# A change to a kernel

A Trainium2 kernel in raw Bass. Each change is traced through the code before it is run; then its result is given, and at the end why.

## The inputs

From the reference program:

~~~python
D_MODEL = 1024
BATCH = 1
SEQ = 256
DEPTH = 2
D_FF = 3 * D_MODEL
FFN_CONV = 3
N_BRANCH = 3
LRU_WIDTH = D_MODEL // 2
LRU_BLOCKS = 8
LRU_BLOCK_DIM = LRU_WIDTH // LRU_BLOCKS
LRU_CONV = 4
LRU_C = 8.0
DIFF_HEADS = 4
DIFF_HEAD_DIM = D_MODEL // 16
DIFF_WIDTH = DIFF_HEADS * 2 * DIFF_HEAD_DIM
ROT_DIM = DIFF_HEAD_DIM // 4
ROPE_THETA = 500000.0
Q_BLOCK = 128
RWKV_HEAD_DIM = 64
RWKV_WIDTH = D_MODEL // 2
RWKV_HEADS = RWKV_WIDTH // RWKV_HEAD_DIM
DECAY_LORA = 64
AAA_LORA = 64
GATE_LORA = 128
MV_LORA = 32
RWKV_COLS = 3 * RWKV_WIDTH + DECAY_LORA + AAA_LORA + GATE_LORA
NORM_EPS = 1e-6
SUBLN_EPS = 1e-5
GN_EPS = 64e-5
O_LX = N_BRANCH * D_MODEL
O_LY = O_LX + LRU_WIDTH
O_Q = O_LY + LRU_WIDTH
O_K = O_Q + DIFF_WIDTH
O_V = O_K + DIFF_WIDTH
O_RW = O_V + DIFF_WIDTH
IN_COLS = O_RW + RWKV_COLS
kernel_name = "hybrid_rglru_diffattn_rwkv7_adaln_block"
~~~

The reference program's inputs, by name, type and shape:

~~~text
x: float32 [1, 256, 1024]
c: float32 [1, 1024]
positions: int32 [1, 256]
w_mod: float32 [2, 1024, 6144]
b_mod: float32 [2, 6144]
norm1_g: float32 [2, 1024]
norm2_g: float32 [2, 1024]
final_g: float32 [1024]
w_in: float32 [2, 1024, 7424]
w_merge_a: float32 [2, 512, 1024]
w_merge_b: float32 [2, 512, 1024]
w_merge_c: float32 [2, 512, 1024]
w_out: float32 [2, 1024, 1024]
lru_conv_w: float32 [2, 4, 512]
lru_conv_b: float32 [2, 512]
lru_wa: float32 [2, 8, 64, 64]
lru_ba: float32 [2, 8, 64]
lru_wx: float32 [2, 8, 64, 64]
lru_bx: float32 [2, 8, 64]
lru_lambda: float32 [2, 512]
diff_lq1: float32 [2, 64]
diff_lk1: float32 [2, 64]
diff_lq2: float32 [2, 64]
diff_lk2: float32 [2, 64]
diff_subln_g: float32 [2, 128]
rwkv_mu: float32 [2, 1792]
rwkv_w0: float32 [2, 512]
rwkv_w2: float32 [2, 64, 512]
rwkv_a0: float32 [2, 512]
rwkv_a2: float32 [2, 64, 512]
rwkv_g2: float32 [2, 128, 512]
rwkv_kk: float32 [2, 512]
rwkv_ka: float32 [2, 512]
rwkv_rk: float32 [2, 8, 64]
rwkv_lnx_g: float32 [2, 512]
rwkv_lnx_b: float32 [2, 512]
rwkv_v0: float32 [1, 512]
rwkv_v1: float32 [1, 1024, 32]
rwkv_v2: float32 [1, 32, 512]
rwkv_vmu: float32 [1, 32]
ffn_up: float32 [2, 1024, 6144]
ffn_conv_w: float32 [2, 3, 6144]
ffn_conv_b: float32 [2, 6144]
ffn_down: float32 [2, 3072, 1024]
~~~

## The kernel

This version passes the check below. Parts that the changes do not touch are left out, as marked.

~~~python
import math
from contextlib import ExitStack
import numpy as np
import concourse.bass as bass
from concourse import mybir
ALU = mybir.AluOpType
ACT = mybir.ActivationFunctionType
F32 = mybir.dt.float32
F32R = mybir.dt.float32r
I32 = mybir.dt.int32
AX_X = mybir.AxisListType.X
P = 128
# ... lines 13 to 19 left out
CH = 64
NCH = S // CH
# ... lines 22 to 24 left out
FIRST = 16
# ... lines 26 to 124 left out
def trunk_kernel(nc, wmain, wmod, small, v1v2, params, consts, lqk, x_t, positions, y_t):
    ctx = ExitStack()
    with ctx:
# ... lines 128 to 370 left out
                sp.wait_ge(rot_zero, l + 1)
                sp.wait_ge(bank_free[g % 4], EMPTIED[g][g % 4] + 1)
                if b >= 2:
                    sp.wait_ge(qk_ready, 4 * l + b - 1)
                for half in (0, 64):
                    for to, of in ((0, 8), (8, 0)):
                        sp.dma_start(R[half + to:half + to + 8, 12 + 2 * (b % 2):14 + 2 * (b % 2), :],
                                     QK[half + of:half + of + 8, 2 * b:2 * b + 2, :]).then_inc(s_rot[b % 2], 16)
            for l in range(L):
                for g in range(PAIRS * l + (3 if l == 0 else 0), PAIRS * l + 4):
                    pair(g)
                if l:
                    sp.wait_ge(lr_mm, 4 * l)
                    sp.wait_ge(chunk_done, NCHUNK * l)
                else:
                    sp.wait_ge(bd_zero, 1)
                if l == 0:
                    sp.dma_start(lora_weights(l, WL, 1024), small[l, :, 0:1024]).then_inc(s_sw, 16)
                for i in range(2):
                    for par in range(2):
                        at = WA + W * i
                        sp.dma_start(SW[64 * par:64 * par + 64, at:at + W].rearrange("p (j m) -> p j m", j=4)
                                     [:, :, 64 * par:64 * par + 64],
                                     small[l, 64 * par:64 * par + 64, 1024 + 256 * i:1280 + 256 * i]
                                     .rearrange("p (j m) -> p j m", j=4)).then_inc(s_sw, 16)
                if l == 0:
                    for half in (0, 1):
                        rows = slice(64 * half, 64 * half + 64)
                        sp.dma_start(CM[rows, 0:NCOMP - 1, :], consts[rows, AT_MASKS:AT_MASKS + (NCOMP - 1) * P]
                                     .rearrange("p (n s) -> p n s", s=P)[:, :, 64 * half:64 * half + 64]).then_inc(s_masks, 16)
                        sp.dma_start(CM[rows, M_ID, :], consts[rows, 64 * half:64 * half + 64]).then_inc(s_masks, 16)
                if l:
                    sp.wait_ge(pair_done, PAIRS * l)
                    sp.dma_start(V1, v1v2[:, 0:256].rearrange("p (k m) -> p k m", k=KT)).then_inc(s_v12, 16)
                    sp.dma_start(lora_weights(l, WL, 1024), small[l, :, 0:1024]).then_inc(s_sw, 16)
                    sp.dma_start(V2[0:32, :], v1v2[0:32, 256:768]).then_inc(s_v12, 16)
                for k in range(4, UP + 4):
                    pair(PAIRS * l + k)
                    if AT + 4 <= k < AT + 8:
                        rotated_rows(l, k - AT - 4)
                with sp.Fori(1, (PAIRS - UP) // 4) as i:
                    for q in range(4):
                        g0 = PAIRS * l + UP + q
                        sp.wait_ge(lo_ready, i * 8 + (2 * (MLP * l + q) - 6))
                        sp.dma_start(ring[:, g0 % SLOTS, :], wmain[i * 4 + g0]).then_inc(s_w[g0 % SLOTS], 16)
            for j in range(4):
                sp.wait_ge(h_pre, 8 * 4 + 2 * j + 2)
                sp.dma_start(y_t[:, 2 * j:2 * j + 2, :], H[:, 2 * j:2 * j + 2, :]).then_inc(s_out, 16)
            sp.wait_ge(s_out, 64)
        @block.gpsimd
        def _(pool):
            pool.memset(SW[:, WA:WA + 2 * W], 0.0).then_inc(bd_zero, 1)
            pool.memset(sm[:, ONE1:ONE1 + 1], 1.0).then_inc(bd_zero, 1)
            pool.memset(sm[:, EPS6:EPS6 + 1], 1e-6).then_inc(bd_zero, 1)
            pool.memset(sm[:, EPS5:EPS5 + 1], 1e-5).then_inc(bd_zero, 1)
            pool.memset(sm[:, EPSG:EPSG + 1], 64e-5).then_inc(bd_zero, 1)
            pool.memset(ones[:, :], 1.0).then_inc(bd_zero, 1)
            def mod_blocks(a, b):
                for n in range(a, b):
                    if n >= FIRST + 2:
                        pool.wait_ge(mod_used, added(n - 2))
                    pool.dma_start(mring[:, n % 2, :], wmod[mod_row(n)]).then_inc(s_m[n % 2], 16)
            def add_squares(n):
                pool.wait_ge(x_sq, 8 * n + 4)
                pool.tensor_tensor(H[:, 0:2, :], H[:, 0:2, :], H[:, 2:4, :], ALU.add).then_inc(sq_add, 1)
                pool.wait_ge(sq_add, 4 * n - 3)
                pool.tensor_tensor(H[:, 0, :], H[:, 0, :], H[:, 1, :], ALU.add).then_inc(sq_add, 1)
                pool.wait_ge(x_sq, 8 * n + 6)
                pool.tensor_tensor(H[:, 4, :], H[:, 4, :], H[:, 5, :], ALU.add).then_inc(sq_add, 1)
                pool.wait_ge(sq_add, 4 * n - 1)
                pool.tensor_tensor(H[:, 0, :], H[:, 0, :], H[:, 4, :], ALU.add).then_inc(sq_add, 1)
            pool.wait_ge(s_w[2], 16)
            for l in range(L):
                m0 = FIRST + 48 * l
                if l == 0:
                    mod_blocks(m0, m0 + 2)
                    pool.wait_ge(mod_used, added(FIRST - 1))
# ... lines 448 to 460 stand in the diff
                    gf = sm[:, GF:GF + 12].rearrange("p (j c) -> p j c", c=3)[:, :, c]
                    pool.tensor_tensor(GM[c], along(gf, P), over(mat(BLOCKS), 4), ALU.mult).then_inc(gm_ready, 1)
                for n in range(4):
                    p, t = 2 + n // 2, n % 2
                    u = unit_no("merge", p)
                    g, b = PAIRS * l + UNITS[u][2], unit_banks(u)[t]
                    pool.wait_ge(bank_free[b], EMPTIED[g][b] + 1)
                    acc = gate_cols(0, t, p % 2)
                    pool.tensor_tensor(acc, acc, gate_cols(1, t, p % 2), ALU.add).then_inc(mg_ready, 1)
                for b in range(2):
                    pool.wait_ge(bon_biased, 4 * l + 2 * b + 2)
# ... lines 472 to 480 stand in the diff
            A = nc.scalar.activation
            act.wait_ge(s_pr, 16)
            act.wait_ge(bd_zero, 6)
            A(sm[:, CSIL:CSIL + 8], PR[:, 0, COL["cc"]:COL["cc"] + 8], ACT.Tanh, scale=0.5).then_inc(pre_act, 1)
            def squares(n, a=0, b=KT):
                if a == 0:
                    act.preload_act_table_set(LOG_EXP)
                if n == 0:
                    act.wait_ge(s_x, 16)
                for m in range(a, b):
                    if n and m % 2 == 0:
                        act.wait_ge(x_tile, 4 * (n - 1) + m // 2 + 1)
                    elif n:
                        g = PAIRS * ((n - 1) // 2) + (OU if n % 2 else PAIRS - 4) + m // 2
                        at = banks_of(g)[0]
                        act.wait_ge(bank_free[at], EMPTIED[g][at] + 1)
                    A(H[:, m, :], X[:, m, :], ACT.Square).then_inc(x_sq, 1)
                if b < KT:
                    return
                act.wait_ge(x_ss, n + 1)
                A(RT[:, :], ps[:, 4, 0:S], ACT.Ln, bias=sm[:, EPS6:EPS6 + 1], scale=1.0 / D).then_inc(astep, tick(n_astep))
                act.wait_ge(astep, n_astep[0])
                A(RT[:, :], RT[:, :], ACT.Exp, scale=-0.5).then_inc(x_rt, 1)
            def shifts(n, u):
                for m in range(KT):
                    act.wait_ge(h_pre, 8 * n + m + 1)
                    if m == 0:
                        act.wait_ge(mod_ready, u + 1)
                    if n % 2:
                        if m == 0:
                            act.wait_ge(pair_done, PAIRS * (n // 2) + OU)
                        A(HH[:, m, :], H[:, m, :], ACT.Identity, bias=mod[:, u, m:m + 1]).then_inc(hh_ready, 1)
                    else:
                        if n == 0 and m < KT - 1:
                            act.wait_ge(h_used, m + 1)
                        elif n == 0:
                            act.wait_ge(pair_done, 2)
                        A(H[:, m, :], H[:, m, :], ACT.Identity, bias=mod[:, u, m:m + 1]).then_inc(h_ready, 1)
            def evac(l, k, out, func=ACT.Identity, scale=1.0):
                g = PAIRS * l + k
                act.wait_ge(pair_done, g + 1)
                return A(out, duo(g % 4), func, scale=scale).then_inc(bank_free[g % 4], 1)
            for l in range(L):
                squares(2 * l)
                shifts(2 * l, 1 if l == 0 else 7)
                if l == 0:
                    act.wait_ge(pair_done, 2)
                    act.wait_ge(cw_ready, 1)
                    for k in range(2):
                        for m in range(2):
                            i = A(G[:, 2 * k + m, :], duo(k)[:, m, :], ACT.Identity, bias=sm[:, CSH + 2 * k + m:CSH + 2 * k + m + 1])
                        i.then_inc(bank_free[k], 1)
                def input_high():
                    act.wait_ge(h_ready, 8 * (l + 1))
                    A(HG0[:, :, :], H[:, 0:4, :], ACT.Copy).then_inc(hg_ready, 1)
                    A(HG1[:, :, :], H[:, 4:8, :], ACT.Copy).then_inc(hg_ready, 1)
                def half_pairs_high(a, b):
                    for y in range(a, b):
                        k, m = LR + y // 2, y % 2
                        g, far = PAIRS * l + k, k >= split_from(l) + 2
                        if m == 0:
                            act.wait_ge(s_w[g % 4], 16 * (g // 4 + 1))
                        if far and m == 0:
                            act.wait_ge(p_half, (GA - LR) * l + k - 2 - split_from(l) + 1)
                        elif far:
                            act.wait_ge(pair_done, g - 2 + 1)
                        A(half_high(y), ring[:, g % 4, m * D:m * D + D], ACT.Copy).then_inc(ph_ready, 1)
                def next_high(k):
                    if l:
                        half_pairs_high(2 * (k + 2 - LR), 2 * (k + 3 - LR))
                if l:
                    input_high()
                    half_pairs_high(2 * (1 - LR), 2 * (3 - LR))
                    evac(l, 0, G[:, 0:2, :])
                    act.wait_ge(zv_up, 1)
                    A(RT[0:32, :], ps[0:32, 6, 0:S], ACT.Copy).then_inc(zv_up, 1)
                    evac(l, 1, G[:, 2:4, :])
# ... lines 558 to 833 left out
        def _(dve):
# ... lines 835 to 924 left out
                    mod_block(n)
            mod_vector(0)
            beside = [FIRST]
            def mod_beside(n):
                for _ in range(n):
                    mod_block(beside[0])
                    beside[0] += 1
            def norm_gain(gain, u):
                dve.wait_ge(mod_ready, u + 1)
                V.scalar_tensor_tensor(Acol[:, :], mod[:, u, :], 1.0, gain, ALU.add, ALU.mult).then_inc(step, tick(n_step))
            def norm(n, A_, u=None):
                after()
                dve.wait_ge(x_rt, n + 1)
                for m in range(KT):
                    if m == 1 and u is not None:
                        mod_vector(u)
                    V.scalar_tensor_tensor(H[:, m, :], X[:, m, :], A_[:, m:m + 1], RT[:, :], ALU.mult, ALU.mult).then_inc(h_pre, 1)
            def shift(src, dst, n, l, mu, out=None):
                V.tensor_tensor(dst[:, :, 1:S], src[:, :, 0:S - 1], src[:, :, 1:S], ALU.subtract).then_inc(step, tick(n_step))
                V.tensor_scalar(dst[:, :, 0:1], src[:, :, 0:1], -1.0, None, ALU.mult).then_inc(step, tick(n_step))
                after()
                for j in range(n):
                    i = V.scalar_tensor_tensor(dst[:, j, :], dst[:, j, :], col(l, "mu", mu + j), src[:, j, :], ALU.mult, ALU.add)
                    if out is None:
                        i.then_inc(step, tick(n_step))
                    else:
                        i.then_inc(out, 1)
            for l in range(L):
                if l == 0:
                    norm_gain(col(l, "n1g", 0, 8), 0)
                norm(2 * l, Acol, 7 if l else None)
                if l:
                    mod_beside(2)
                if l == 0:
                    for n in range(8, FIRST):
                        mod_block(n)
                    mod_vector(1)
                    dve.wait_ge(mod_ready, 2)
                    two = ring[:, 0:2, :].rearrange("p s f -> p (s f)").rearrange("p (q k o) -> p q k o", q=4, k=KT)
                    for k in range(KT):
                        if k == 0:
                            for g in range(2):
                                dve.wait_ge(s_w[g], 16)
                            V.tensor_scalar(CWA, two[:, :, k, :], mod[:, 1, k:k + 1], None, ALU.mult).then_inc(cw_acc, 1)
                        else:
                            dve.wait_ge(cw_acc, k)
                            V.scalar_tensor_tensor(CWA, two[:, :, k, :], mod[:, 1, k:k + 1], CWA, ALU.mult, ALU.add).then_inc(cw_acc, 1)
                    dve.wait_ge(cw_mm, 1)
                    V.tensor_copy(sm[:, CSH:CSH + 4], ps[:, 5, 0:4]).then_inc(cw_ready, 1)
                def half_pairs_low(a, b):
                    for y in range(a, b):
                        s = (PAIRS * l + LR + y // 2) % 4
                        part = slice(y % 2 * D, y % 2 * D + D)
                        dve.wait_ge(ph_ready, 2 * (GA - LR) * l + 2 * (LR - split_from(l)) + y + 1)
                        V.tensor_tensor(RLO[:, s, part], ring[:, s, part], half_high(y).bitcast(F32), ALU.subtract).then_inc(pl_ready, 1)
                def early_low(k):
                    if l:
                        half_pairs_low(2 * (k - LR), 2 * (k + 1 - LR))
                def input_low():
                    dve.wait_ge(pair_done, PAIRS * l + split_from(l))
                    if l:
                        dve.wait_ge(zv_up, 1)
                    for i, high in enumerate((HG0, HG1)):
                        dve.wait_ge(hg_ready, 2 * l + i + 1)
                        V.tensor_tensor(HGL[:, 4 * i:4 * i + 4, :], H[:, 4 * i:4 * i + 4, :], high[:, :, :].bitcast(F32),
                                        ALU.subtract).then_inc(hgl_ready, 1)
                early_low(1)
                dve.wait_ge(bank_free[(PAIRS * l) % 4], EMPTIED[PAIRS * l][(PAIRS * l) % 4] + 1)
                shift(G[:, 0:2, :], YA[:, 0:2, :], 2, l, 0, lora_z)
                if l:
                    input_low()
                early_low(2)
                if l:
                    dve.wait_ge(zv_up, 2)
                    zv = RT[0:32, :]
                    V.tensor_tensor(YB[0:32, 2, 1:S], zv[:, 0:S - 1], zv[:, 1:S], ALU.subtract).then_inc(step, tick(n_step))
                    V.tensor_scalar(YB[0:32, 2, 0:1], zv[:, 0:1], -1.0, None, ALU.mult).then_inc(step, tick(n_step))
# ... lines 1002 to 1008 stand in the diff
                for k in (1, 2):
                    g = PAIRS * l + k
                    dve.wait_ge(bank_free[g % 4], EMPTIED[g][g % 4] + 1)
                shift(G[:, 2:6, :], K_, 4, l, 2)
                early_low(4)
                after()
                for j in range(4):
                    V.tensor_scalar(KK[:, j, :], K_[:, j, :], col(l, "kk", j), None, ALU.mult).then_inc(kk_raw, 1)
                if l:
                    V.tensor_copy(VF, V_).then_inc(vf_moved, 1)
                early_low(5)
                dve.wait_ge(lora_act, 10 * l + 8)
                V.tensor_scalar(AB[:, :, :], AB[:, :, :], 0.5, 0.5, ALU.mult, ALU.add).then_inc(step, tick(n_step))
                V.tensor_scalar(LD, LD, -0.5 * EM05, -0.5 * EM05, ALU.mult, ALU.add).then_inc(step, tick(n_step))
                after()
                for j in range(4):
                    V.tensor_tensor_scan(CUM[:, j, :], C[:, RESET:RESET + S], LD[:, j, :], 0.0, ALU.mult, ALU.add).then_inc(step, tick(n_step))
                for k in (3, 4):
                    g = PAIRS * l + k
# ... lines 1028 to 1035 stand in the diff
                mids = sm[:, MIDS:MIDS + 16]
                V.tensor_copy(mids, cum4[:, :, CH // 2 - 1]).then_inc(step, tick(n_step))
                after()
                V.tensor_tensor(cum4, cum4, along(mids, CH), ALU.subtract).then_inc(step, tick(n_step))
                after()
                V.tensor_tensor(sm[:, GF:GF + 12].rearrange("p (j c) -> p j c", c=3),
                                cum4.rearrange("p (j c) t -> p j c t", c=NCH)[:, :, 0:3, CH - 1],
                                mids.rearrange("p (j c) -> p j c", c=NCH)[:, :, 1:4], ALU.add).then_inc(cc_ready, 1)
                if l:
                    half_pairs_low(2, 4)
                for j in range(4):
                    V.tensor_scalar(BON[:, j, :], AB[:, j, :], -1.0, col(l, "ka", j), ALU.add, ALU.mult).then_inc(step, tick(n_step))
                after()
                V.scalar_tensor_tensor(K_, BON[:, :, :], 1.0, K_, ALU.add, ALU.mult).then_inc(step, tick(n_step))
                after()
                if l == 0:
                    half_pairs_low(0, 2)
                    input_low()
                    half_pairs_low(2, 4)
                for k in (5, 6):
                    g = PAIRS * l + k
                    dve.wait_ge(bank_free[g % 4], EMPTIED[g][g % 4] + 1)
                if l:
                    dve.wait_ge(vf_moved, 1)
                shift(G[:, 10:14, :], V_, 4, l, 10)
                if l:
                    half_pairs_low(4, 6)
                after()
                for j in range(4):
                    V.scalar_tensor_tensor(BON[:, j, :], R_[:, j, :], col(l, "rk", j), K_[:, j, :], ALU.mult, ALU.mult).then_inc(rk_ready, 1)
                if l:
                    V.tensor_tensor(VF, VF, V_, ALU.subtract).then_inc(step, tick(n_step))
                    dve.wait_ge(zv_up, 7)
                    V.tensor_scalar(LRI, LRI, 0.5, 0.5, ALU.mult, ALU.add).then_inc(step, tick(n_step))
                    after()
                    V.tensor_tensor(LRI, LRI, VF, ALU.mult).then_inc(v_ready, 1)
                    dve.wait_ge(v_ready, 1)
# ... lines 1073 to 1079 stand in the diff
                    V.tensor_scalar(E[:, 2 * b:2 * b + 2, :], duo(4 + b), 1e-24, None, ALU.max).then_inc(kk_max, 1)
                half_pairs_low(7, 8)
                dve.wait_ge(kk_rt, 2 * (l + 1))
                V.tensor_tensor(KK[:, :, :], KK[:, :, :], E[:, :, :], ALU.mult).then_inc(kk_used, 1)
                V.tensor_tensor(LRA, CUM, LD, ALU.subtract).then_inc(cm_ready, 1)
                dve.wait_ge(kk_used, l + 1)
                V.tensor_tensor(AB[:, :, :], AB[:, :, :], KK[:, :, :], ALU.mult).then_inc(step, tick(n_step))
                half_pairs_low(8, 10)
                if l:
                    dve.wait_ge(v_ready, 2)
                dve.wait_ge(bon_mm, l + 1)
                for b in range(2):
                    V.tensor_tensor(BON[:, 2 * b:2 * b + 2, :], duo(6 + b), V_[:, 2 * b:2 * b + 2, :], ALU.mult).then_inc(bon_ready, 1)
                half_pairs_low(10, 12)
                dve.wait_ge(exps, 4 * l + 2)
                V.tensor_tensor(R_, R_, E[:, :, :], ALU.mult).then_inc(feat, 1)
                dve.wait_ge(exps, 4 * l + 3)
                V.tensor_tensor(K_, K_, LRI, ALU.mult).then_inc(feat, 1)
                after()
                V.tensor_tensor(AB[:, :, :], AB[:, :, :], LRI, ALU.mult).then_inc(feat, 1)
                dve.wait_ge(exps, 4 * l + 4)
                V.scalar_tensor_tensor(KK[:, :, :], KK[:, :, :], -1.0, LRA, ALU.mult, ALU.mult).then_inc(feat, 1)
                half_pairs_low(12, 14)
                for k in (LR, LR + 1):
                    g = PAIRS * l + k
                    dve.wait_ge(bank_free[g % 4], EMPTIED[g][g % 4] + 1)
                for j in range(4):
                    V.tensor_scalar(XC[:, j, :], ZX[:, j, :], col(l, "cw", 12 + j), col(l, "cb", j), ALU.mult, ALU.add).then_inc(step, tick(n_step))
                for d in (1, 2, 3):
                    if d == 3:
                        half_pairs_low(14, 16)
                    after()
                    for j in range(4):
                        i = V.scalar_tensor_tensor(XC[:, j, d:S], ZX[:, j, 0:S - d], col(l, "cw", 4 * (3 - d) + j), XC[:, j, d:S],
                                                   ALU.mult, ALU.add)
                        if d == 3:
                            i.then_inc(xc_ready, 1)
                        else:
                            i.then_inc(step, tick(n_step))
                def weights_low(x):
                    if x in POOL_LOW:
                        return
                    dve.wait_ge(wh_ready, NCHUNK * l + x + 1)
                    V.tensor_tensor(chunk_of(RLO, l, x), chunk_of(ring, l, x), chunk_high(x).bitcast(F32), ALU.subtract).then_inc(wl_ready, 1)
                def gated(p):
                    u, half = unit_no("merge", p), p % 2
                    g = PAIRS * l + UNITS[u][2]
                    v = unit_no("gate", p)
                    gv = PAIRS * l + UNITS[v][2]
                    dve.wait_ge(pair_done, g + 1)
                    for b in unit_banks(v):
                        dve.wait_ge(bank_free[b], EMPTIED[gv][b] + 1)
                    for t, b in enumerate(unit_banks(u)):
                        gate = gate_cols(min(p // 2, 1), t, half)
                        V.scalar_tensor_tensor(gate, gate, 1.0, ps[:, b, :], ALU.add, ALU.mult).then_inc(bank_free[b], 1)
                    if p >= 4:
                        for t, b in enumerate(unit_banks(u)):
                            acc = gate_cols(0, t, half)
                            dve.wait_ge(mg_ready, 4 * l + 2 * half + t + 1)
                            dve.wait_ge(bank_free[b], EMPTIED[g][b] + 1)
                            V.tensor_tensor(acc, acc, gate_cols(1, t, half), ALU.add).then_inc(merged, 1)
                def dve_chunks(a, b):
                    for x in range(a, b):
                        u = ENDS.get(x - 3)
                        if u in (3, 4, 6):
                            gated(UNITS[u][1])
                        weights_low(x)
                for b in range(4):
                    g = PAIRS * l + AT + b
                    dve.wait_ge(bank_free[g % 4], EMPTIED[g][g % 4] + 1)
                    dve.wait_ge(s_rot[b % 2], 64 * (2 * l + b // 2 + 1))
                    tmp = R[:, 12 + 2 * (b % 2):14 + 2 * (b % 2), :]
                    if b >= 2:
                        dve.wait_ge(qk_ready, 4 * l + b - 1)
                    qk = QK[:, 2 * b:2 * b + 2, :]
                    V.tensor_tensor(tmp, tmp, over(SIN[:, :], 2), ALU.mult).then_inc(rope_mul, 1)
                    V.tensor_tensor(qk, qk, over(COS[:, :], 2), ALU.mult).then_inc(step, tick(n_step))
                    after()
                    dve.wait_ge(rope_mul, 4 * l + b + 1)
# ... lines 1159 to 1165 stand in the diff
                def branch_low(n, out, y, high):
                    dve.wait_ge(yh_ready, 4 * l + n + 1)
                    V.tensor_tensor(out, y, high.bitcast(F32), ALU.subtract).then_inc(yl_ready, 1)
                def read_scores(tt):
                    sc = S0 if tt == 0 else S1
                    for n, (t, c, h0, nh) in enumerate(SCORES):
                        if t != tt:
                            continue
                        if n == 5:
                            dve_chunks(8, 9)
                        dve.wait_ge(sc_mm, 6 * l + n + 1)
                        b = SCORE_BANK[n]
                        if tt == 0:
                            V.tensor_tensor(sc[:, c], quad(b), over(C[:, NEG0 + P:NEG0 + 2 * P], 4), ALU.add).then_inc(sc_read, 1)
                        else:
                            V.tensor_tensor(sc[:, c, h0:h0 + 2, :], duo(b), over(C[:, NEG0:NEG0 + 2 * P], 2), ALU.add).then_inc(sc_read, 1)
                    dve.wait_ge(sc_read, 6 * l + (2 if tt == 0 else 6))
                    if tt:
                        dve_chunks(9, 10)
                        dve.wait_ge(p_exp, 16 * l + 8)
                    V.reduce_max(sm[:, MX:MX + 8].rearrange("p (c h) -> p c h", c=2), sc, AX_X).then_inc(step, tick(n_step))
                    after()
                    V.tensor_scalar(sm[:, MX:MX + 8], sm[:, MX:MX + 8], -0.125, None, ALU.mult).then_inc(mx_ready, 1)
                def weights(tt):
                    sc = S0 if tt == 0 else S1
                    ls = LSUM if tt == 0 else LSUM1
                    dve.wait_ge(p_exp, 16 * l + 8 * (tt + 1))
                    V.reciprocal(sm[:, ls:ls + 8], sm[:, ls:ls + 8]).then_inc(step, tick(n_step))
                    after()
                    V.tensor_scalar(sm[:, ls + 4:ls + 8], sm[:, ls + 4:ls + 8], sm[:, NLAM + l:NLAM + l + 1], None,
                                    ALU.mult).then_inc(step, tick(n_step))
                    for h in range(4):
                        V.tensor_scalar(sc[:, 0, h, :], sc[:, 0, h, :], sm[:, ls + h:ls + h + 1], None, ALU.mult).then_inc(step, tick(n_step))
                    after()
                    for h in range(4):
                        V.scalar_tensor_tensor(sc[:, 0, h, :], sc[:, 1, h, :], sm[:, ls + 4 + h:ls + 5 + h], sc[:, 0, h, :],
                                               ALU.mult, ALU.add).then_inc(p_ready, 1)
                read_scores(0)
                dve_chunks(4, 5)
                for j in range(4):
                    dve.wait_ge(lr_act, 8 * l + j + 1)
                    V.tensor_scalar(LRA[:, j, :], LRA[:, j, :], 1.0, sm[:, N8 + 4 * l + j:N8 + 4 * l + j + 1], ALU.add, ALU.mult).then_inc(la_ready, 1)
                dve.wait_ge(lr_act, 8 * (l + 1))
                dve.wait_ge(xc_ready, 4 * (l + 1))
                V.scalar_tensor_tensor(XC, LRI, 1.0, XC, ALU.add, ALU.mult).then_inc(step, tick(n_step))
                dve.wait_ge(la_act, 2 * (l + 1))
                V.tensor_tensor(LRA, E[:, :, :], E[:, :, :], ALU.mult).then_inc(step, tick(n_step))
                after()
                V.scalar_tensor_tensor(LRA, LRA, 1.0, ZX, ALU.add, ALU.mult).then_inc(lq_ready, 1)
                dve_chunks(5, 6)
                dve.wait_ge(lq_rt, l + 1)
                V.scalar_tensor_tensor(LRI, LRA, 0.5, XC, ALU.mult, ALU.mult).then_inc(step, tick(n_step))
                dve_chunks(6, 7)
                after()
                for j in range(4):
                    V.tensor_tensor_scan(ZX[:, j, :], E[:, j, :], LRI[:, j, :], 0.0, ALU.mult, ALU.add).then_inc(step, tick(n_step))
                after()
                for k in (LR + 2, LR + 3):
                    g = PAIRS * l + k
                    dve.wait_ge(bank_free[g % 4], EMPTIED[g][g % 4] + 1)
                for j in range(4):
                    V.tensor_tensor(YA[:, j, :], YA[:, j, :], ZX[:, j, :], ALU.mult).then_inc(ya_ready, 1)
                dve_chunks(7, 8)
                read_scores(1)
                dve_chunks(10, 11)
                weights(0)
                dve_chunks(11, 12)
                branch_low(0, YAL[:, :, :], YA[:, :, :], YH[:, :, :])
                dve_chunks(12, 13)
                weights(1)
                dve_chunks(13, 14)
                mod_beside(2)
                dve_chunks(14, 16)
                mod_beside(2)
                for n, b in enumerate((7, 4)):
                    dve.wait_ge(as_rt, 2 * l + n + 1)
                    e = E[:, 2 * n:2 * n + 2, :]
                    V.scalar_tensor_tensor(YB[:, 2 * n:2 * n + 2, :], duo(b), sm[:, SUBG + l:SUBG + l + 1], e,
                                           ALU.mult, ALU.mult).then_inc(yb_ready, 1)
                dve_chunks(16, 17)
                mod_vector(6 * l + 2)
                mod_beside(0 if l else 2)
                dve_chunks(17, 18)
                def blocks_of_two(at, src, mask, odd):
                    m = over(every_other(small_mask(mask), odd), 8)
                    return V.tensor_tensor(E[:, at, :].rearrange("p (j n) -> p j n", j=8), every_other(src, odd), m, ALU.mult)
                dve.wait_ge(s_masks, 64)
                base = NSTEP * l
                mm0 = SOLVED[-1] * l
                for n, (kind, par, v, b) in enumerate(STEPS):
                    dve.wait_ge(t_mm, mm0 + SOLVED[n])
                    if kind == "ak":
                        V.tensor_tensor(Mm[:, par], oct(b), over(small_mask(M_UP), 8), ALU.mult).then_inc(t_ev, 1)
                    elif kind == "n":
                        V.tensor_tensor(Nm[:, par], oct(b), over(small_mask(M_LOW), 8), ALU.mult).then_inc(t_ev, 1)
                    elif kind == "nt":
                        blocks_of_two(par, oct(b), M_U1, 1).then_inc(t_ev, 1)
                        if par:
                            for p2 in range(2):
                                dve.wait_ge(t_ev, base + step_no("n", p2, 0) + 1)
                                blocks_of_two(2 + p2, Nm[:, p2], M_L1, 0).then_inc(step, tick(n_step))
                            dve.wait_ge(i_ready, 2 * (l + 1))
                            dve.wait_ge(t_ev, base + n + 1)
                            for p2 in range(2):
                                for at, T_, odd in ((p2, TTm[:, p2], 1), (2 + p2, Tm[:, p2], 0)):
                                    if at >= 2:
                                        dve.wait_ge(step, n_step[0] - 1 + p2)
                                    V.tensor_tensor(every_other(T_, odd), every_other(T_, odd),
                                                    E[:, at, :].rearrange("p (j n) -> p j n", j=8), ALU.add).then_inc(t_init, 1)
                            dve_chunks(18, 19)
                    elif kind == "m":
                        V.tensor_tensor(Mm[:, par], oct(b), over(small_mask(LEVELS[v]), 8), ALU.mult).then_inc(t_ev, 1)
                        if par == 1 and v == 0:
                            branch_low(1, YBL[:, :, :], YB[:, :, :], YH[:, :, :])
                        elif par == 1 and v < 4:
                            mod_beside(1)
                    else:
                        V.tensor_tensor(TTm[:, par], TTm[:, par], oct(b), ALU.add).then_inc(t_ev, 1)
                        if par == 1 and v < len(LEVELS) - 1:
                            for p2 in range(2):
                                dve.wait_ge(t_ev, base + step_no("x", p2, v) + 1)
                                V.transpose(flat(Tm[:, p2]), flat(TTm[:, p2])).then_inc(t_turned, 1)
# ... lines 1288 to 1293 stand in the diff
                    V.tensor_tensor(dst, oct(4 + n), over(small_mask(M_UPI), 8), ALU.mult).then_inc(rb_ev, 1)
                gated(3)
                for c in range(NCH):
                    tt, rows = c // 2, slice(64 * (c % 2), 64 * (c % 2) + 64)
# ... lines 1298 to 1303 stand in the diff
                        if c == 0:
                            V.tensor_tensor(ST, quad(5), GM[c], ALU.mult).then_inc(st_ready, 1)
                        else:
                            dve.wait_ge(st_ready, 3 * l + c)
                            V.tensor_tensor(ST, ST, quad(5), ALU.add).then_inc(step, tick(n_step))
# ... lines 1309 to 1315 stand in the diff
                for b in range(2):
                    dve.wait_ge(o_ev, 2 * (l + 1))
                    V.tensor_tensor(KK[:, 2 * b:2 * b + 2, :], AB[:, 2 * b:2 * b + 2, :], GG[:, 2 * b:2 * b + 2, :], ALU.mult).then_inc(gn_kk, 1)
                dve_chunks(30, 32)
                for b in range(2):
                    dve.wait_ge(gn_inv, 2 * l + b + 1)
                    dve.wait_ge(gn_kk, 4 * l + 2)
                    k_ = KK[:, 2 * b:2 * b + 2, :]
                    V.tensor_tensor(k_, k_, E[:, 2 * b:2 * b + 2, :], ALU.mult).then_inc(gn_kk, 1)
                    dve.wait_ge(gn_kk, 4 * l + 3 + b)
                    V.tensor_tensor(AB[:, 2 * b:2 * b + 2, :], k_, BON[:, 2 * b:2 * b + 2, :], ALU.add).then_inc(yc_ready, 1)
                dve_chunks(32, 33)
                for b in range(2):
                    branch_low(2 + b, YCL[:, 2 * b:2 * b + 2, :], AB[:, 2 * b:2 * b + 2, :], YCH[:, 2 * b:2 * b + 2, :])
                dve_chunks(33, 36)
                def out_low(j, half):
                    def part(ap):
                        return ap.rearrange("p (m f) -> p m f", m=2)[:, :, W * half:W * half + W]
                    dve.wait_ge(oh_ready, 4 * l + j + 1)
                    b = (PAIRS * l + OU + j) % 4
                    V.tensor_tensor(part(RLO[:, b, :]), part(ring[:, b, :]), part(OWH[j].bitcast(F32)), ALU.subtract).then_inc(ol_ready, 1)
                def merged_low(k):
                    dve.wait_ge(mh_ready, 4 * l + k + 1)
                    V.tensor_tensor(ML[:, 2 * k:2 * k + 2, :], duo(4 + k), MH[:, 2 * k:2 * k + 2, :].bitcast(F32),
                                    ALU.subtract).then_inc(ml_ready, 1)
                gated(4)
                mod_vector(6 * l + 3)
                out_low(0, 0)
                out_low(1, 0)
                merged_low(0)
                merged_low(1)
                gated(5)
                out_low(0, 1)
                out_low(1, 1)
                merged_low(2)
                merged_low(3)
                for j in (2, 3):
                    out_low(j, 0)
                    out_low(j, 1)
                mod_beside(2)
                u = 2 if l == 0 else 8
                dve.wait_ge(mod_ready, u + 1)
                V.tensor_scalar(sm[:, FH:FH + 8], mod[:, u, :], 0.5, None, ALU.mult).then_inc(step, tick(n_step))
                after()
                def residual(g, j, scale):
                    for i in range(2):
                        m = 2 * j + i
                        if m < 6 or m == 7:
                            dve.wait_ge(pair_done, g + 1)
                        elif g % PAIRS < UP:
                            dve.wait_ge(out_half, l + 1)
                        else:
                            dve.wait_ge(half_done, MLP * (l + 1))
                        V.scalar_tensor_tensor(X[:, m, :], residual_ps(g, j, i), scale[:, m:m + 1], X[:, m, :],
                                               ALU.mult, ALU.add).then_inc((x_tile, bank_free[banks_of(g)[0]])[i], 1)
                g0 = PAIRS * l + UP
                def low(i, n):
                    b = (g0 + n) % 4
                    for h in range(2):
                        part = slice(h * D, h * D + D)
                        dve.wait_ge(hi_ready, i * 8 + (2 * (MLP * l + n) + h + 1))
                        V.tensor_tensor(WLO[:, n % 2, part], ring[:, b, part], WH[:, n % 2, part].bitcast(F32),
                                        ALU.subtract).then_inc(lo_ready, 1)
                norm_gain(col(l, "n2g", 0, 8), 3 if l == 0 else 9)
                for j in range(4):
                    if j >= 2:
                        low(0, j - 2)
                    residual(PAIRS * l + OU + j, j, sm[:, FH:FH + 8])
                norm(2 * l + 1, Acol, 6 * l + 4)
                u = 4 if l == 0 else 10
                for m in range(KT):
                    dve.wait_ge(hh_ready, KT * l + m + 1)
                    V.scalar_tensor_tensor(HL[:, m, :], H[:, m, :], mod[:, u, m:m + 1], HH[:, m, :].bitcast(F32),
                                           ALU.add, ALU.subtract).then_inc(hl_ready, 1)
                def conv_read(i, q):
                    if q < 0:
                        return i + EMPTIED[g0 + q + 4][(g0 + q) % 4]
# ... lines 1393 to 1420 left out
                if l == 0:
                    for n in range(4, FT):
                        up_tile(n // 4, n % 4)
                        mod_beside(UP_BLOCKS[n])
# ... lines 1425 to 1431 left out
                for n in range(MLP - FT):
# ... lines 1433 to 1436 left out
                    mod_beside(DN_BLOCKS[l][n])
# ... lines 1438 to 1446 left out
        def _(pe):
# ... lines 1448 to 1549 left out
            for l in range(L):
# ... lines 1551 to 1838 left out
                for c in range(NCH):
# ... lines 1840 to 1842 left out
                    if c < NCH - 1:
# ... lines 1844 to 1858 left out
                    if c < NCH - 1:
# ... lines 1860 to 2063 left out
~~~

## The check

Each version is built for the chip and then run in the instruction-level simulator with its race detector on. The run must end, and the outputs must be finite and agree with the reference within bounds. A version can fail by a data race, a semaphore race, a deadlock, NaN or inf, wrong values, a read of memory that it has not written, or a refusal by the build. The simulator fills memory that was never written with NaN and refuses most reads of bytes that still belong to an earlier tile.

## Change 1, to the kernel above

~~~diff
--- before.py
+++ after.py
@@ -448,13 +448,12 @@
                 else:
                     pool.wait_ge(pair_done, PAIRS * l)
                 pool.memset(R[:, 12:16, :], 0.0).then_inc(rot_zero, 1)
-                m1 = m0 + 16
-                mod_blocks(m0 + 2, m1)
+                mod_blocks(m0 + 2, m0 + 10)
                 for i, x in enumerate(POOL_LOW):
                     pool.wait_ge(wh_ready, NCHUNK * l + x + 1)
                     pool.tensor_tensor(chunk_of(RLO, l, x), chunk_of(ring, l, x), chunk_high(x).bitcast(F32), ALU.subtract).then_inc(pool_low, 1)
                     if i < 7:
-                        mod_blocks(m1 + i, m1 + i + 1)
+                        mod_blocks(m0 + 10 + i, m0 + 11 + i)
                 pool.wait_ge(zy_ev, 4 * (l + 1))
                 pool.wait_ge(yb_ready, 2 * (l + 1))
                 for c in range(3):
@@ -472,9 +471,9 @@
                     pool.wait_ge(lora_act, 10 * (l + 1))
                     pool.tensor_tensor(BON[:, 2 * b:2 * b + 2, :], BON[:, 2 * b:2 * b + 2, :], GG[:, 2 * b:2 * b + 2, :],
                                        ALU.mult).then_inc(bon_gated, 1)
-                mod_blocks(m1 + 7, m1 + 8)
+                mod_blocks(m0 + 17, m0 + 24)
                 add_squares(2 * l + 1)
-                mod_blocks(m1 + 8, 66 if l == 0 else m0 + 32)
+                mod_blocks(m0 + 24, 66 if l == 0 else m0 + 32)
                 add_squares(2 * l + 2)
         @block.scalar
         def _(act):
@@ -1002,7 +1001,6 @@
                     after()
                     V.scalar_tensor_tensor(YB[0:32, 2, :], YB[0:32, 2, :], PR[0:32, l, COL["vmu"]:COL["vmu"] + 1], zv,
                                            ALU.mult, ALU.add).then_inc(zv_ready, 1)
-                mod_beside(2)
                 early_low(3)
                 if l == 0:
                     derived()
@@ -1028,8 +1026,6 @@
                     dve.wait_ge(bank_free[g % 4], EMPTIED[g][g % 4] + 1)
                 early_low(6)
                 shift(G[:, 6:10, :], R_, 4, l, 6)
-                if l:
-                    mod_beside(2)
                 early_low(7)
                 after()
                 cum4 = CUM.rearrange("p j (c t) -> p (j c) t", t=CH)
@@ -1073,7 +1069,6 @@
                     V.tensor_tensor(V_, V_, LRI, ALU.add).then_inc(v_ready, 1)
                 if l == 0:
                     half_pairs_low(4, 6)
-                    mod_beside(2)
                 half_pairs_low(6, 7)
                 dve.wait_ge(kk_mm, l + 1)
                 for b in range(2):
@@ -1159,7 +1154,7 @@
                     V.tensor_tensor(qk, qk, tmp, ALU.add).then_inc(qk_ready, 1)
                     if b < 2:
                         half_pairs_low(16 + 2 * b, 18 + 2 * b)
-                    if b == 1 or b == 3:
+                    if b == 3:
                         mod_beside(2)
                     if b == 2:
                         dve_chunks(0, 4)
@@ -1288,6 +1283,7 @@
                             if v == 3:
                                 gated(2)
                             mod_beside(1)
+                mod_beside(1)
                 for n in range(4):
                     dst = (RKm if n < 2 else RBm)[:, n % 2]
                     dve.wait_ge(rb_mm, 4 * l + n + 1)
@@ -1298,6 +1294,7 @@
                     if c:
                         dve.wait_ge(u_mm, 3 * l + c)
                         V.tensor_tensor(WY[rows, tt, :], ps[rows, 4, :], WY[rows, tt, :], ALU.add).then_inc(u_ready, 1)
+                        mod_beside(1 if c < NCH - 1 else 2)
                     if c < NCH - 1:
                         dve.wait_ge(s_mm, 3 * l + c + 1)
                         dve.wait_ge(gm_ready, 3 * l + c + 1)
@@ -1309,7 +1306,7 @@
                             after()
                             V.tensor_tensor(ST, ST, GM[c], ALU.mult).then_inc(st_ready, 1)
                         dve_chunks(27 + c, 28 + c)
-                        if c == 1:
+                        if c:
                             mod_beside(1)
                 dve.wait_ge(gg_ready, 4 * (l + 1))
                 dve.wait_ge(bon_gated, 2 * (l + 1))
~~~

### Trace

1. Hunks in order.
 - Pool, R memset hunk: the run of `mod_blocks` before the POOL_LOW loop now ends at m0+10 instead of m0+16. The loop loads m0+10+i. Touches `mring[:, n % 2, :]`, `s_m`, `mod_used`.
 - Pool, `bon_gated` hunk: blocks m0+17 to m0+23 come before `add_squares(2 * l + 1)`, and the remainder after it.
 - DVE: `mod_beside(2)` removed before `early_low(3)` (both layers).
 - DVE: `mod_beside(2)` removed after the R_ shift (layer 1).
 - DVE: `mod_beside(2)` removed after `half_pairs_low(4, 6)` (layer 0).
 - DVE rope loop: `mod_beside(2)` only at b == 3, no longer at b == 1.
 - DVE: `mod_beside(1)` added before the rb loop.
 - DVE state loop: `mod_beside(1 if c < NCH - 1 else 2)` added in `if c:`.
 - DVE state loop: `if c == 1` becomes `if c`, inside `c < NCH - 1`.

2. Is the Pool block range still gapless? Layer 0 has m0 = 16. The calls cover 16–17, then 18–25, then 26+i for i = 0..6, so 26–32. Then come 33–39 and 40–65. Layer 1 has m0 = 64: 66–73, 74–80, 81–87, 88–95. This assumes POOL_LOW has at least 7 entries. Its length is not printed, but the old text had the same need (m1+7 followed seven in-loop blocks). No block is missed or doubled, so the range closes.

3. Is the DVE total per layer unchanged? Layer 0 removes 2 + 2 + 2 = 6 (zv place, half-pairs place, rope b == 1). Layer 1 removes 2 + 2 + 2 = 6 as well. Added: 1 before the rb loop; with NCH = 256/64 = 4, c = 1, 2, 3 give 1 + 1 + 2 = 4; and `if c` gains c == 2, which is 1 more. The sum is 6, so the total balances. What remains is where each block falls.

4. Which blocks belong to which vector? At start, blocks up to 7 precede `mod_vector(0)`. Then `for n in range(8, FIRST): mod_block(n)` with FIRST = 16 precedes `mod_vector(1)`. Pool ends at block 64 + 32 = 96, and the vectors used run 0..11, so each vector takes 8 blocks. Vector u needs blocks 8u..8u+7. The bodies of `mod_block`, `mod_vector`, `added` and `mod_row` are left out.

5. Layer 1, up to `mod_vector(6 * l + 2)` = `mod_vector(8)`, which needs 64..71. The cursor should stand at 64, since `mod_vector(7)` in the layer's norm needs 56..63. Calls: 2 after norm (64, 65), 2 at rope b == 3 (66, 67), 2 after `dve_chunks(13, 14)` (68, 69), 2 after `dve_chunks(14, 16)` (70, 71). That is exactly 8, so layer 1 closes.

6. Layer 0, same place: `mod_vector(2)` needs 16..23. The cursor begins at `beside = [FIRST]`, 16. The `if l: mod_beside(2)` after norm is skipped. The two early calls are removed. Rope b == 1 is gone and b == 3 gives 16, 17. After `dve_chunks(13, 14)` come 18, 19. After `dve_chunks(14, 16)` come 20, 21. Then stand `dve_chunks(16, 17)` and `mod_vector(6 * l + 2)`. Only afterwards comes `mod_beside(0 if l else 2)`, which gives 22, 23. So vector 2 is closed with six of its eight blocks issued. Before the change the count there was 2 + 2 + 2 + 2 + 2 + 2 = 12, i.e. 16..27, enough.

7. Could another printed call supply 22 and 23 first? `dve_chunks` calls only `gated` and `weights_low`; `read_scores`, `weights` and `branch_low` contain no block; `derived()` is not printed, but it is not named as part of the cursor's work. The DVE lines from the layer loop to this point are all printed or in the diff. No other call moves `beside[0]`.

8. Is the eight-per-vector reading supported by later counts? After `mod_vector(2)`, layer 0 does 22, 23. The solve steps give `v < 4` on "m" with v = 1, 2, 3, which is 3, and about one per "x" level below the last. With five levels that is 4. Then come 1 before the rb loop, 4 + 2 in the state loop, and 2 before FH. The sum is 16, so the cursor reaches 40 before `norm(1, Acol, 4)`, whose `mod_vector(4)` needs 32..39. The level count is not printed, but five fits a 64-wide chunk, and then the use by `mod_vector(4)` matches exactly. `mod_vector(3)` comes at cursor 38, with 32 needed. Only vector 2 of layer 0 falls short.

9. What happens at the short vector? Vectors are published in order through `mod_ready`, as `dve.wait_ge(mod_ready, u + 1)` shows, and blocks through `mod_used` with `added(n)`. If vector 2 is finished behind a wait for block 23's accumulation, on DVE itself or through another engine that waits for it, the increment comes from `mod_block(23)`, which stands later in DVE's own stream. The Trainium skill says the VectorE queue is strict FIFO, so DVE cannot reach it. DVE then stops before `mod_beside(0 if l else 2)`. Without such a wait, vector 2 would be formed from partial data and used as the layer 0 output gate through `FH`, giving wrong values or an unwritten read. The body is left out, so the mode is inferred.

10. Pool side at the same point. `mod_blocks(m0 + 2, m0 + 10)` reaches n = 24, waiting for `added(22)`, and n = 25, waiting for `added(23)`. Both need DVE blocks 22 and 23. With DVE stopped, Pool waits at block 24 and never reaches the POOL_LOW chunks, `gm_ready`, `mg_ready` or `bon_gated`. If DVE passed `mod_vector(2)`, 22 and 23 would be consumed directly after it and Pool would proceed. Pool is therefore not an independent fault here.

11. Later Pool gates. In layer 0 the POOL_LOW loop's i-th load, n = 26+i, needs `added(24+i)`. Blocks 24 onward are consumed in the solve, with no Pool result other than `pool_low` evidently needed there; its consumer is left out. Block 39 before `add_squares(1)` needs `added(37)`. Cursor 38 is reached by the `c` loop's last block, before residual and the squares, so this closes. For `gm_ready`: DVE waits for it at c = 0, when Pool has to have loaded up to 32, needing `added(30)`. The cursor there is 24 + 7 + 1 = 32, so 30 is used and this closes. Block 39's wait follows `gm_ready` and `bon_gated` on Pool. `mod_beside` at c = 1, 2, 3 reaches 37, and the loads 33–37 come after `bon_gated`. These loads follow the `mg_ready` adds, which wait on the banks of merge units 2 and 3 being emptied by `gated(2)` and `gated(3)`. `gated(3)` stands before the c loop, so this closes too. `bon_biased` is signalled in left-out lines.

12. Weighing. The totals and the Pool ring are consistent; the misplaced point is `mod_vector(2)` of layer 0, which comes after six of eight blocks on every schedule. The most likely form is a wait whose increment lies behind it in the same queue. Wrong values or an unwritten read come second, should the hidden body not wait on the block count. The forecast is a deadlock in layer 0.

Verdict before the run: it deadlocks (chance of passing: 6 in 100).

### Result

The version deadlocked.

~~~text
DeadlockException: Deadlock detected!
simulate(): machine quiescent with 6 timeline(s) still parked — deadlock:
  Core 0: DVE waits for PE, PE waits for DVE.
  The program has branches, so an instruction said to be still to come may never run.
  Core 0: DVE is stuck at I-2821 (TensorTensor, kernel.py:921): mod_summed (Sem132) is 2 and must be >= 3. PE I-5947 (Matmult, kernel.py:1465) would add 1, but comes 10 instructions after I-5937, where PE is stuck; 9 more instructions would add to it.
  Core 0: PE is stuck at I-5937 (EventSemaphore, just before kernel.py:1465): mod_block_used (Sem131) is 20 and must be >= 22. DVE I-2824 (TensorScalarPtr, kernel.py:916) would add 1, but comes 2 instructions after I-2821, where DVE is stuck; 73 more instructions would add to it.
  Core 0: PL is stuck at I-460 (DMACopy, kernel.py:432): mod_block_used (Sem131) is 20 and must be >= 21. DVE I-2824 (TensorScalarPtr, kernel.py:916) would add 1, but comes 2 instructions after I-2821, where DVE is stuck; 73 more instructions would add to it.
  Core 0: ACT is stuck at I-1001 (EventSemaphore, just before kernel.py:717): operands_turned (Sem186) is 0 and must be >= 1. PE I-5951 (Matmult, kernel.py:1750) would add 1, but comes 14 instructions after I-5937, where PE is stuck; 15 more instructions would add to it.
  Core 0: SP is stuck at I-174 (DMACopy, kernel.py:368): pair_done (Sem123) is 24 and must be >= 25. PE I-5975 (Matmult, kernel.py:1674) would add 1, but comes 34 instructions after I-5937, where PE is stuck; 84 more instructions would add to it.
~~~

## Trying a fix

Step 6 found it: DVE waits for `mod_summed` 3 at `mod_vector(2)`. PE's wait for `mod_block_used` 22, two above the 20 reached, lacks blocks 22 and 23. Both must precede that call; moving the printed `mod_beside(0 if l else 2)` supplies them and keeps later counts.

~~~diff
--- before.py
+++ after.py
@@ -1239,6 +1239,6 @@
                                            ALU.mult, ALU.mult).then_inc(yb_ready, 1)
                 dve_chunks(16, 17)
+                mod_beside(0 if l else 2)
                 mod_vector(6 * l + 2)
-                mod_beside(0 if l else 2)
                 dve_chunks(17, 18)
                 def blocks_of_two(at, src, mask, odd):
~~~

The cursor reaches 24 before vector 2, and Pool, stopped at block 24, has already issued loads 22 and 23. Layer 1 is unaffected, and its eight blocks precede vector 8. The remaining risk is block 33, used at c == 1: Pool loads it only after `bon_gated`, which needs `bon_biased` and `lora_act` from left-out lines. If either rests on a later state step, a second cycle appears; an earlier signal seems likelier. Chance of passing: 73 in 100.

The patched version passed the check.

The run ends cleanly, so the second cycle that the forecast feared at block 33 through `bon_gated` does not arise in the simulator; the patched version was not run on a chip. The patch cures the fault. It gives up the placing of layer 0's blocks 22 and 23 behind `mod_vector(2)`, and no part of the change. By the printed counts, a layer 0 call at rope b == 1, in place of the moved one, would also supply them; that version was not run.

## Why change 1 failed

The rule is that a wait must not stand ahead of an instruction of its own in-order stream that it needs, directly or through another engine. Here the order of the calls is in the printed code and the cycle through PE is in the message, since the bodies of `mod_vector` and `mod_block` are left out, and the Trainium skill's page on the tensor engine calls the VectorE queue strict FIFO. The passing kernel was protected because it issued 12 blocks, 16 to 27, before that vector. A chip would hang too (not run).

The trace in hindsight. The trace's forecast of a deadlock in layer 0 was right, and step 6 decided it. Step 9 inferred the form from left-out bodies of `mod_vector` and `mod_block`; the result settles it as a wait "through another engine", namely PE. It also bears out step 4's eight blocks per vector at this point. Step 10 holds: Pool waits for 21, as expected for its load of block 24. Steps 8 and 11 rested on an unprinted level count; step 11 also left `bon_biased` open. The patched version keeps those places and ends cleanly.

To carry over. When calls that advance a shared cursor are moved, recount for each layer how many blocks stand before every consumer, since an unchanged total per layer can hide a consumer placed ahead of blocks that it needs.
